# A change to a kernel

A Trainium2 kernel in raw Bass. Each change is traced through the code before it is run; then its result is given, and at the end why.

## The inputs

From the reference program:

~~~python
D_MODEL = 1024
BATCH = 1
SEQ = 2048
DEPTH = 1
EPS = 1e-6
HEAD_DIM = 64
GLA_HEADS = 4
GLA_DK = 48
GLA_DV = 96
GLA_WIDTH = GLA_HEADS * GLA_DV
GLA_GATE_RANK = 16
GLA_GATE_TEMP = 16.0
GLA_CHUNK = 64
LRU_WIDTH = 256
LRU_BLOCKS = 8
LRU_BLOCK = LRU_WIDTH // LRU_BLOCKS
LRU_C = 8.0
LRU_CONV = 4
SWA_HEADS = 6
SWA_WIDTH = SWA_HEADS * HEAD_DIM
DILATED_PATTERNS = ((128, 1), (512, 4), (2048, 16))
SWA_BLOCK = 128
ROPE_THETA = 500000.0
ROPE_DIM = HEAD_DIM // 4
MIX_WIDTH = GLA_WIDTH + LRU_WIDTH + SWA_WIDTH
FFN_DIM = 2816
FFN_CONV = 3
IN_SPLITS = (GLA_HEADS * GLA_DK, GLA_HEADS * GLA_DK, GLA_WIDTH, GLA_WIDTH, GLA_GATE_RANK,
             LRU_WIDTH, LRU_WIDTH, SWA_WIDTH, SWA_WIDTH, SWA_WIDTH)
IN_COLS = sum(IN_SPLITS)
kernel_name = 'hymba_style_gla_rglru_dilated_swa_trunk'
_drawn_inputs = setup_inputs
def setup_inputs(seed: int = 0) -> dict:
    key = jax.random.key(seed)
    ks = jax.random.split(key, 22)
    a0 = jax.random.uniform(ks[12], (DEPTH, LRU_WIDTH), jnp.float32, minval=0.9, maxval=0.999)
    a_base = a0 ** (1.0 / LRU_C)
    lru_lambda = jnp.log(a_base) - jnp.log1p(-a_base)
    return {
        'x': jax.random.normal(ks[0], (BATCH, SEQ, D_MODEL), jnp.float32),
        'norm_mix': _gain(ks[1], (DEPTH, D_MODEL)),
        'w_in': _normal(ks[2], (DEPTH, D_MODEL, IN_COLS), D_MODEL ** -0.5),
        'gla_w_gate': _normal(ks[3], (DEPTH, GLA_GATE_RANK, GLA_HEADS * GLA_DK), GLA_GATE_RANK ** -0.5),
        'gla_b_gate': _normal(ks[4], (DEPTH, GLA_HEADS * GLA_DK), 0.1),
        'gla_norm': _gain(ks[5], (DEPTH, GLA_DV)),
        'lru_conv_w': _normal(ks[6], (DEPTH, LRU_CONV, LRU_WIDTH), LRU_CONV ** -0.5),
        'lru_conv_b': _normal(ks[7], (DEPTH, LRU_WIDTH), 0.02),
        'lru_w_a': _normal(ks[8], (DEPTH, LRU_BLOCKS, LRU_BLOCK, LRU_BLOCK), LRU_BLOCK ** -0.5),
        'lru_b_a': _normal(ks[9], (DEPTH, LRU_WIDTH), 0.1),
        'lru_w_x': _normal(ks[10], (DEPTH, LRU_BLOCKS, LRU_BLOCK, LRU_BLOCK), LRU_BLOCK ** -0.5),
        'lru_b_x': _normal(ks[11], (DEPTH, LRU_WIDTH), 0.1),
        'lru_lambda': lru_lambda,
        'lru_norm': _gain(ks[13], (DEPTH, LRU_WIDTH)),
        'swa_norm': _gain(ks[14], (DEPTH, SWA_WIDTH)),
        'w_out': _normal(ks[15], (DEPTH, MIX_WIDTH, D_MODEL), MIX_WIDTH ** -0.5),
        'norm_ffn': _gain(ks[16], (DEPTH, D_MODEL)),
        'ffn_w_up': _normal(ks[17], (DEPTH, D_MODEL, 2 * FFN_DIM), D_MODEL ** -0.5),
        'ffn_conv_w': _normal(ks[18], (DEPTH, FFN_CONV, 2 * FFN_DIM), FFN_CONV ** -0.5),
        'ffn_conv_b': _normal(ks[19], (DEPTH, 2 * FFN_DIM), 0.02),
        'ffn_w_down': _normal(ks[20], (DEPTH, FFN_DIM, D_MODEL), FFN_DIM ** -0.5),
        'norm_final': _gain(ks[21], (D_MODEL,)),
    }
def setup_inputs(seed=0):
    import zlib
    import numpy as np
    out = dict(_drawn_inputs(seed))
    spreads = {}
    factors = {'gla_b_gate': 4.209, 'lru_b_a': 5.98, 'lru_b_x': 4.622, 'ffn_conv_b': 4.633}
    for name, (base, spread) in spreads.items():
        noise = np.random.default_rng([zlib.crc32(name.encode()), seed]).standard_normal(out[name].shape)
        drawn = base * np.exp(spread * noise) if base else spread * noise
        out[name] = __import__('jax').numpy.asarray(drawn.astype(out[name].dtype))
    for name, factor in factors.items():
        out[name] = (out[name] * factor).astype(out[name].dtype)
    return out
~~~

## The kernel

This version passes the check below. Parts that the changes do not touch are left out, as marked.

~~~python
from contextlib import ExitStack
import numpy as np
import concourse.bass as bass
from concourse import mybir
F32 = mybir.dt.float32
F32R = mybir.dt.float32r
BF16 = mybir.dt.bfloat16
ALU = mybir.AluOpType
ACT = mybir.ActivationFunctionType
AX = mybir.AxisListType
P = 128
D = 1024
KT = D // P
S = 2048
NB = 512
BLOCKS = S // NB
# ... lines 17 to 45 left out
def product(pe, out, w_hi, w_lo, x_hi, x_lo, x_ready=None):
# ... lines 47 to 50 left out
        pe.matmul(out, w_hi[k], x_hi[k], start=(k == 0), stop=False)
        pe.matmul(out, w_hi[k], x_lo[k], start=False, stop=False)
# ... lines 53 to 58 left out
        def sb(name, shape, dt=F32):
            return ctx.enter_context(nc.sbuf_tensor(name, shape, dt))
        def sem(name):
            used.append(nc.alloc_semaphore(name))
            return used[-1]
        x_hi = sb("ip_x_hi", [P, KT, S], F32R)
        x_lo = sb("ip_x_lo", [P, KT, S], F32R)
        w_hi = sb("ip_w_hi", [P, 2, KT, P], F32R)
        w_lo = sb("ip_w_lo", [P, 2, KT, P], F32R)
        w_raw = sb("ip_w_raw", [P, KT, P])
        staged = sb("ip_staged", [P, 2, NB])
        rstd = sb("ip_rstd", [P, S])
        MAP = 62464
        sb("front_map", [P, MAP // 4])
        gain = sb("ip_gain", [P, KT])
        ones = sb("ip_ones", [P, P])
        eps = sb("ip_eps", [P, 1])
        def placed(name, shape, offset, dt=F32):
            return nc.alloc_sbuf_tensor_at(name, shape, dt, offset=FRONT_ORIGIN + offset)
        x_in = placed("ip_x_in", [P, 2, KT, NB], 0)
        squares = placed("ip_squares", [P, 3, NB], 32768)
        total = placed("ip_total", [P, 2, 2, NB], 38912)
# ... lines 81 to 107 left out
        root = placed("lr_root", [P, LT, NB], 32768)
# ... lines 109 to 124 left out
        banks = [ctx.enter_context(nc.psum_tensor(f"ip_bank{i}", [P, NB], F32)) for i in range(8)]
# ... lines 126 to 133 left out
        square_ready = sem("ip_square_ready")
# ... lines 135 to 137 left out
        rstd_ready = sem("ip_rstd_ready")
        w_loaded = sem("ip_w_loaded")
        w_scaled = sem("ip_w_scaled")
        w_hi_ready = sem("ip_w_hi_ready")
        w_ready = sem("ip_w_ready")
        product_done = sem("ip_product_done")
        bank_free = sem("ip_bank_free")
        curved = sem("ip_curved")
        stored = [sem(f"ip_stored{i}") for i in range(2)]
# ... lines 147 to 214 left out
        def blk(b):
            return slice(b * NB, (b + 1) * NB)
# ... lines 217 to 852 left out
            def sum_squares(b):
                for odd in range(2):
                    pe.wait_ge(added[odd], KT // 2 * (b + 1))
                if b >= 2:
                    pe.wait_ge(bank_free, 8 + b - 1)
                elif b:
                    pe.wait_ge(std_ready, 1)
                for odd in range(2):
                    ins = pe.matmul(banks[SUM_BANK[b]][:, :], ones[:, :], total[:, b % 2, odd, :], start=(odd == 0),
                                    stop=(odd == 1))
                ins.then_inc(sum_done, 1)
# ... lines 864 to 978 left out
CW = HEADS * HD
# ... lines 980 to 991 left out
def dilated_attention(nc, proj_t, masks, ident, ident_bf, swa_gain, v_scratch, o_scratch, mix_t, w_down, s_t):
    with ExitStack() as ctx:
        used = []
        ctx.callback(free_semaphores, nc, used)
        def sb(name, shape, dt=F32):
            return ctx.enter_context(nc.sbuf_tensor("at_" + name, shape, dt))
        def sem(name):
            used.append(nc.alloc_semaphore("at_" + name))
            return used[-1]
# ... lines 1001 to 1004 left out
        gain = sb("gain", [P, GROUPS])
        eps = sb("eps", [P, 1])
# ... lines 1007 to 1017 left out
        squares = sb("squares", [P, CW])
# ... lines 1019 to 1022 left out
        def bank(name, n=1):
            return ctx.enter_context(nc.psum_tensor("at_" + name, [P, n * NB], F32))
# ... lines 1025 to 1058 left out
        stored = [sem(f"stored{i}") for i in range(2)]
# ... lines 1060 to 1063 left out
        rstd_ready = sem("rstd_ready")
# ... lines 1065 to 1070 left out
        def blk(b):
            return slice(b * NB, (b + 1) * NB)
# ... lines 1073 to 1549 left out
        lo = slice(head * HD, head * HD + rot // 2)
        hi = slice(head * HD + rot // 2, head * HD + rot)
# ... lines 1552 to 1565 left out
OUT_SLABS = KT // 2
HALVES = 2
HALF = S // HALVES
HB = HALF // NB
TAPS = 3
OC = KT // 2
# ... lines 1572 to 1579 stand in the diff
        def sb(name, shape, dt=F32):
            return ctx.enter_context(nc.sbuf_tensor("op_" + name, shape, dt))
# ... lines 1582 to 1601 stand in the diff
# ... lines 1602 to 1605 left out
        w_hi_ready = sem("w_hi_ready")
        w_ready = sem("w_ready")
        mix_loaded = [sem(f"mix_loaded{i}") for i in range(RING)]
        mix_hi_ready = sem("mix_hi_ready")
        mix_ready = sem("mix_ready")
        x_loaded = [sem(f"x_loaded{i}") for i in range(2)]
        product_done = sem("product_done")
        added = sem("added")
        square_ready = sem("square_ready")
        summed = sem("summed")
# ... lines 1616 to 1628 stand in the diff
        def _(sp):
# ... lines 1630 to 1637 left out
            def load_mix(b):
                for k in range(KT):
# ... lines 1640 to 1642 left out
                    if n >= RING:
# ... lines 1644 to 1655 stand in the diff
# ... lines 1656 to 1661 left out
            sp.dma_start(gain[:, :], norm_gain).then_inc(gain_in, 16)
            load_mix(1)
# ... lines 1664 to 1685 stand in the diff
                act.wait_ge(first_loaded, 16)
                act.activation(w_hi[:, :, 0:P], w_raw[:, 0, :, 0:P], ACT.Copy).then_inc(first_hi_ready, 1)
# ... lines 1688 to 1691 left out
            def high(b, ks):
                if b >= 2 and ks[0] == 0:
                    act.wait_ge(product_done, KT * (b - 1))
# ... lines 1695 to 1701 stand in the diff
                    act.wait_ge(added, n + 1)
# ... lines 1703 to 1708 stand in the diff
                act.wait_ge(std_ready, b + 1)
                act.activation(rstd[:, blk(b)], rstd[:, blk(b)], ACT.Exp, scale=-0.5).then_inc(rstd_ready, 1)
# ... lines 1711 to 1718 left out
            for b in range(BLOCKS):
                if b + 1 < BLOCKS:
                    high(b + 1, range(KT // 2))
                if b:
                    root(b - 1)
# ... lines 1724 to 1735 stand in the diff
                        ins = pool.tensor_tensor(total[:, b % 2, :], total[:, b % 2, :], squares[:, n % 2, :], ALU.add)
# ... lines 1737 to 1742 left out
        def _(dve):
# ... lines 1744 to 1748 left out
            def weights_low(n):
# ... lines 1750 to 1752 left out
                dve.tensor_tensor(w_lo[:, :, at], w_raw[:, n % 2, :, skip:], w_hi[:, :, at].bitcast(F32), ALU.subtract).then_inc(w_ready, 1)
# ... lines 1754 to 1760 stand in the diff
# ... lines 1761 to 1766 left out
            def norm(b, k):
                if b == 0 and k == 0:
# ... lines 1769 to 1775 stand in the diff
                first, second = xs[0], xs[1]
                if o == T1:
# ... lines 1778 to 1789 left out
                else:
                    if k == 0:
                        dve.wait_ge(h_stored[B10], 16)
# ... lines 1793 to 1798 stand in the diff
# ... lines 1799 to 1801 left out
# ... lines 1802 to 1814 stand in the diff
            def sum_squares(b):
                pe.wait_ge(summed, KT * (b + 1))
                if b:
                    pe.wait_ge(std_ready, b)
                pe.matmul(sum_bank[:, :], ones[:, :], total[:, b % 2, :], start=True, stop=True).then_inc(sum_done, 1)
            for b in range(BLOCKS):
                if b:
                    pe.wait_ge(mix_ready, KT * (b + 1))
                for m in range(KT):
# ... lines 1824 to 1830 left out
# ... lines 1831 to 1846 stand in the diff
        def sb(name, shape, dt=F32):
            return ctx.enter_context(nc.sbuf_tensor("ff_" + name, shape, dt))
# ... lines 1849 to 1855 stand in the diff
        MAP = 14 * TILE + RING * SLOT + 2 * 8192 + 4096 + 3 * 2048 + U_BYTES + 8192 + 8192 + 3 * 2048
# ... lines 1857 to 1887 stand in the diff
        ones = sb("ones", [P, P])
        eps = sb("eps", [P, 1])
        banks = [ctx.enter_context(nc.psum_tensor(f"ff_bank{i}", [P, NB], F32)) for i in range(8)]
        out_rstd = rstd[:, 0:HALF]
        total = rstd[:, HALF:S]
        consts_in = sem("consts_in")
# ... lines 1894 to 1907 stand in the diff
        product_done = sem("product_done")
# ... lines 1909 to 1923 left out
        d_hi_ready = sem("d_hi_ready")
        d_lo_ready = sem("d_lo_ready")
        down_done = sem("down_done")
# ... lines 1927 to 1930 left out
        square_ready = sem("square_ready")
# ... lines 1932 to 1935 left out
        rstd_ready = sem("rstd_ready")
# ... lines 1937 to 1940 left out
        DOWN = [("A11", "B11", 0, True), ("A12", "B21", 0, False), ("S2", "T2", 1, True), ("S1", "T1", 0, True),
                ("S3", "T3", 1, False), ("S4", "B22", 0, False), ("A22", "T4", 1, False)]
# ... lines 1943 to 1960 left out
        def slot(half, m):
            return (m + 5 * half) % RING
        def raw_number(half, n):
# ... lines 1964 to 1970 stand in the diff
            return slot(half, 3 + 2 * (n % 4))
# ... lines 1972 to 1983 left out
        def blk(b):
            return slice(b * NB, (b + 1) * NB)
# ... lines 1986 to 1988 left out
        def source(half, m):
            name, g = ORDER[m]
            if name in ("S1", "S2"):
                return s12[:, int(name[1]) - 1, :]
            return raw[:, g % 2, RAW_AT[name], :]
        NORM = [(B00, B00, 0, 0), (T3, "B01", 0, 1), (B11, B11, 1, 1), (B10, B10, 1, 0)]
# ... lines 1995 to 1999 left out
        def _(sp):
            def load_piece(half, i):
                at, _, kappa, b = NORM[i // KH]
# ... lines 2003 to 2010 stand in the diff
                    before, h = (g - 2, half) if g >= 2 else (g - 2 + PAIRS, half - 1)
# ... lines 2012 to 2021 stand in the diff
            def store_t(half, g):
                i, I = g // 2, KP * half + g // 2
# ... lines 2024 to 2056 left out
            def load_x(half, i):
# ... lines 2058 to 2066 left out
                sp.dma_start(x_of[b][:, k, :], x2_t[:, k, in_half(half, b)]).then_inc(x_in[2 * b + k // OC], 16)
            def store_out(half, b):
# ... lines 2069 to 2084 stand in the diff
                        store_out(0, 0)
# ... lines 2086 to 2109 left out
        def _(pool):
            def combine_b(o):
                for k in range(KH):
# ... lines 2113 to 2123 left out
                    else:
                        ins = pool.tensor_tensor(b_raw[:, T3, k, :], b_raw[:, B11, k, :], b_raw[:, T3, k, :], ALU.subtract)
                    ins.then_inc(t_ready, 1)
# ... lines 2127 to 2134 stand in the diff
                pool.tensor_tensor(s12[:, 0, :], raw[:, g % 2, 2, :], raw[:, g % 2, 3, :], ALU.add).then_inc(s_ready, 1)
                pool.wait_ge(s_ready, 4 * G + 1)
                if G:
                    pool.wait_ge(w_lo_ready, use_at(h, "S2", before) + 1)
                pool.tensor_tensor(s12[:, 1, :], s12[:, 0, :], raw[:, g % 2, 0, :], ALU.subtract).then_inc(s_ready, 1)
                pool.tensor_tensor(raw[:, g % 2, 2, :], raw[:, g % 2, 0, :], raw[:, g % 2, 2, :], ALU.subtract).then_inc(s_ready, 1)
# ... lines 2141 to 2180 left out
            def totals(half, ts):
                for t in ts:
# ... lines 2183 to 2185 left out
                    if t in (0, OC):
                        if half:
                            pool.wait_ge(sum_done, HB)
                        else:
                            pool.wait_ge(normed, 4 * KH)
                        pool.tensor_copy(total[:, blk(b)], squares[:, t % 2, :]).then_inc(totalled, 1)
# ... lines 2192 to 2201 stand in the diff
                    if half == 0 and g:
# ... lines 2203 to 2233 left out
        def _(act):
            def high_b(half, i):
# ... lines 2236 to 2238 left out
                elif o in NORM_AT:
                    if o == B11:
                        act.wait_ge(d_lo_ready, 2 * RAW_FIVE)
# ... lines 2242 to 2255 stand in the diff
                    act.wait_ge(product_done, USES * half + m - RING + 1)
                elif half:
                    j = slot(half, m)
                    if j < 3:
# ... lines 2260 to 2266 stand in the diff
                if G:
# ... lines 2268 to 2271 left out
            def tap(half, g, a):
                G = PAIRS * half + g
# ... lines 2274 to 2279 stand in the diff
                    I = G // 2
# ... lines 2281 to 2295 left out
            def high_step(half, n):
                N = STEPS * half + n
                act.wait_ge(d_in[raw_number(half, n)], 32 * loads_of(half, n))
                if n >= 4:
                    act.wait_ge(down_done, OC * (N - 3))
# ... lines 2301 to 2307 stand in the diff
                    act.wait_ge(down_done, down_count(half, KP - 1, o))
                    act.activation(e_down[:, o, :], banks[o][:, :], ACT.Copy).then_inc(e_down_ready, 1)
            def square(half, t):
# ... lines 2311 to 2314 left out
                    act.wait_ge(tail_summed, t - 3 * OC - 1)
# ... lines 2316 to 2321 stand in the diff
                    act.wait_ge(tail_summed, OC)
                else:
                    act.wait_ge(sum_done, n)
                act.activation(out_rstd[:, blk(b)], banks[SUM[b]][:, :], ACT.Ln, bias=eps[:, :], scale=1.0 / D).then_inc(std_ready, 1)
                act.wait_ge(std_ready, n)
# ... lines 2327 to 2345 stand in the diff
                    def high_next(i):
# ... lines 2347 to 2401 left out
        def _(dve):
            dve.memset(ones[:, :], 1.0).then_inc(consts_ready, 1)
            dve.memset(eps[:, :], EPS).then_inc(consts_ready, 1)
            def norm_b(i):
                slot, _, kappa, b = NORM[i // KH]
# ... lines 2407 to 2412 stand in the diff
                                         op0=ALU.mult, op1=ALU.mult).then_inc(normed, 1)
            def low_b(half, i):
                o, k = HI[i // KH], i % KH
                dve.wait_ge(b_hi_ready, 28 * half + 4 * HI_AT[o] + k + 1)
# ... lines 2417 to 2428 stand in the diff
                a, b = ((0, 0), (1, 1), (1, 0), (0, 1))[q]
# ... lines 2430 to 2467 left out
            def low_step(half, n):
# ... lines 2469 to 2475 stand in the diff
                at_start = OC * GROUPS_OF_DRAINS * half
# ... lines 2477 to 2485 left out
            def scale_out(half, b, tiles):
                dve.wait_ge(rstd_ready, HB * half + (1 if b else 2))
                for o in tiles:
                    at = x_of[b][:, o, :]
                    dve.scalar_tensor_tensor(out=at, in0=at, scalar=gain[:, 1, o:o + 1], in1=out_rstd[:, blk(b)],
# ... lines 2491 to 2503 stand in the diff
                    ahead = [LEAD + 7 * g + i for i in range(7)] if g + 1 < PAIRS else []
# ... lines 2505 to 2550 left out
        def _(pe):
            pe.wait_ge(consts_ready, 2)
            def multiply(half, m):
# ... lines 2554 to 2576 left out
                for k in range(KH):
# ... lines 2578 to 2584 stand in the diff
                N = STEPS * half + n
                q, i = divmod(n, KP)
                fresh = DOWN[q][3]
# ... lines 2588 to 2590 left out
                for o in range(OC):
# ... lines 2592 to 2597 left out
# ... lines 2598 to 2605 stand in the diff
                pe.matmul(banks[SUM[b]][:, :], ones[:, :], total[:, blk(b)], start=True, stop=True).then_inc(sum_done, 1)
# ... lines 2607 to 2612 stand in the diff
                    if n == 70:
# ... lines 2614 to 2628 left out
def program(nc, t, out_t):
# ... lines 2630 to 2632 left out
    mix_t = nc.dram_tensor("mix_t", [KT, P, S], F32, kind="Internal").ap()
    x2_t = nc.dram_tensor("x2_t", [P, KT, S], F32, kind="Internal").ap()
    h_t = nc.dram_tensor("h_t", [7, P, KH, NB], F32, kind="Internal").ap()
# ... lines 2636 to 2650 stand in the diff
# ... lines 2651 to 2684 left out
    conv = np.concatenate([a["ffn_conv_w"][0], a["ffn_conv_b"]])
# ... lines 2686 to 2691 left out
    out_t = nc.dram_tensor("out_t", [P, KT, S], F32, kind="ExternalOutput").ap()
# ... lines 2693 to 2695 left out
~~~

## The check

Each version is built for the chip and then run in the instruction-level simulator with its race detector on. The run must end, and the outputs must be finite and agree with the reference within bounds. A version can fail by a data race, a semaphore race, a deadlock, NaN or inf, wrong values, a read of memory that it has not written, or a refusal by the build. The simulator fills memory that was never written with NaN and refuses most reads of bytes that still belong to an earlier tile.

## Change 1, to the kernel above

~~~diff
--- before.py
+++ after.py
@@ -1572,8 +1572,11 @@
 KP = PAIRS // 2
 KH = KT // 2
 FFN_ORIGIN = 9344
+RING_SLOTS = 11
+AT_RING, AT_S, AT_B_HI, AT_RAW, AT_B_LO = 86048, 131104, 135200, 143392, 159776
+OP_SQUARES, OP_TOTAL, OP_MIX_EVEN, OP_W_RAW, OP_MIX_IN = 84000, 88096, 159776, 192544, 208928
 B00, T1, T2, B10, T3, T4, B11 = range(7)
-def output_projection(nc, mix_t, x_t, w_slabs, norm_gain, rstd, x2_t, h_t, origin):
+def output_projection(nc, mix_t, x_t, w_slabs, norm_gain, rstd, x2_t, h_t, origin, x2_stored, h_in, slab_in, slabs):
     with ExitStack() as ctx:
         used = []
         ctx.callback(free_semaphores, nc, used)
@@ -1582,20 +1585,31 @@
         def sem(name):
             used.append(nc.alloc_semaphore("op_" + name))
             return used[-1]
-        w_raw = sb("w_raw", [P, 2, KT, 2 * P])
-        x_third = nc.alloc_sbuf_tensor_at("op_x_third", [P, KT, NB], F32, offset=origin)
-        w_hi = sb("w_hi", [P, KT, D], F32R)
-        w_lo = sb("w_lo", [P, KT, D], F32R)
+        sb("map", [P, 217120 // 4])
+        def placed(name, shape, offset, dt=F32):
+            return nc.alloc_sbuf_tensor_at("op_" + name, shape, dt, offset=origin + offset)
         RING = 4
-        mix_in = sb("mix_in", [P, RING, NB])
-        mix_hi = sb("mix_hi", [P, 2, KT, NB], F32R)
-        mix_lo = sb("mix_lo", [P, 2, KT, NB], F32R)
-        x = sb("x", [P, 2, KT, NB])
-        squares = sb("squares", [P, 2, NB])
-        total = sb("total", [P, 2, NB])
-        ones = sb("ones", [P, P])
-        eps = sb("eps", [P, 1])
-        gain = sb("gain", [P, KT])
+        w_hi = placed("w_hi", [P, KT, D], 0, F32R)
+        w_lo = placed("w_lo", [P, KT, D], 32768, F32R)
+        x_first = placed("x_first", [P, KT, NB], 67616)
+        squares = placed("squares", [P, 2, NB], OP_SQUARES)
+        total = placed("total", [P, 2, NB], OP_TOTAL)
+        mix_odd = [placed(f"mix_odd_{name}", [P, KT, NB], 92192 + 16384 * i, F32R) for i, name in enumerate(("hi", "lo"))]
+        h_raw = placed("h_raw", [P, 7, KH, NB], AT_B_LO)
+        h_hi = placed("h_hi", [P, KH, NB], AT_B_HI, F32R)
+        h_lo = placed("h_lo", [P, KH, NB], AT_B_LO, F32R)
+        slab = placed("slab", [P, 2, 4, KH * P], AT_RAW)
+        slab_sums = placed("slab_sums", [P, 2, KH * P], AT_S)
+        slot = placed("slot", [P, 2, KH * P], AT_RING + (RING_SLOTS - 1) * 2 * KH * P * 4, F32R)
+        ones = placed("ones", [P, P], 124960)
+        eps = placed("eps", [P, 1], 125472)
+        gain = placed("gain", [P, KT], 125504)
+        x_second = placed("x_second", [P, KT, NB], 127008)
+        x_third = placed("x_third", [P, KT, NB], 143392)
+        mix_even = [placed(f"mix_even_{name}", [P, KT, NB], OP_MIX_EVEN + 16384 * i, F32R) for i, name in enumerate(("hi", "lo"))]
+        mix_hi, mix_lo = (mix_even[0], mix_odd[0]), (mix_even[1], mix_odd[1])
+        w_raw = placed("w_raw", [P, 2, KT, 2 * P], OP_W_RAW)
+        mix_in = placed("mix_in", [P, RING, NB], OP_MIX_IN)
         banks = [ctx.enter_context(nc.psum_tensor(f"op_bank{i}", [P, NB], F32)) for i in range(4)]
         sum_bank = ctx.enter_context(nc.psum_tensor("op_sum_bank", [P, NB], F32))
         consts_ready = sem("consts_ready")
@@ -1616,13 +1630,14 @@
         sum_done = sem("sum_done")
         std_ready = sem("std_ready")
         rstd_ready = sem("rstd_ready")
-        stored = sem("stored")
         gain_in = sem("gain_in")
         normed = sem("normed")
         t_ready = sem("t_ready")
+        slab_summed = sem("slab_summed")
+        h_hi_ready = sem("h_hi_ready")
         h_stored = [sem(f"h_stored{o}") for o in range(7)]
         block = ctx.enter_context(nc.Block())
-        xs = [x[:, 0, :, :], x[:, 1, :, :], x_third[:, :, :], x[:, 0, :, :]]
+        xs = [x_first[:, :, :], x_second[:, :, :], x_third[:, :, :], x_first[:, :, :]]
         def blk(b):
             return slice(b * NB, (b + 1) * NB)
         @block.sync
@@ -1644,12 +1659,23 @@
                         sp.wait_ge(mix_ready, n - RING + 1)
                     sp.dma_start(mix_in[:, n % RING, :], mix_t[k, :, blk(b)]).then_inc(mix_loaded[n % RING], 16)
             def load_x(b):
-                if b == 2:
-                    sp.wait_ge(w_ready, OUT_SLABS)
                 if b == 3:
                     sp.wait_ge(h_stored[T1], 16)
                     sp.wait_ge(h_stored[T4], 16)
                 sp.dma_start(xs[b], x_t[:, :, blk(b)]).then_inc(x_loaded[b % 2], 16)
+            def load_first_of_ffn():
+                sp.wait_ge(product_done, KT * 3)
+                for o in (B00, T1, T2, B10, T3, T4, B11):
+                    sp.wait_ge(h_stored[o], 16)
+                    if o == T3:
+                        sp.wait_ge(w_ready, OUT_SLABS)
+                    if o == B11:
+                        sp.wait_ge(mix_ready, KT * BLOCKS)
+                    sp.dma_start(h_raw[:, o, :, :], h_t[o]).then_inc(h_in[o], 16)
+                sp.wait_ge(x2_stored, 16 * 3)
+                sp.wait_ge(square_ready, KT * 3)
+                for g in range(2):
+                    sp.dma_start(slab[:, g, :, :], slabs[g]).then_inc(slab_in[g], 16)
             def store_h(o, at, done, count):
                 sp.wait_ge(done, count)
                 sp.dma_start(h_t[o], at).then_inc(h_stored[o], 16)
@@ -1664,22 +1690,21 @@
             load_x(2)
             for b in range(BLOCKS):
                 sp.wait_ge(added, KT * (b + 1))
-                sp.dma_start(x2_t[:, :, blk(b)], xs[b]).then_inc(stored, 16)
+                sp.dma_start(x2_t[:, :, blk(b)], xs[b]).then_inc(x2_stored, 16)
                 if b == 0:
                     load_mix(2)
                 if b == 1:
-                    store_h(B00, x[:, 0, 0:KH, :], normed, KH)
-                    store_h(B10, x[:, 0, KH:, :], normed, KT)
+                    store_h(B00, xs[0][:, 0:KH, :], normed, KH)
+                    store_h(B10, xs[0][:, KH:, :], normed, KT)
                     load_mix(3)
-                    store_h(B11, x[:, 1, KH:, :], normed, 2 * KT)
-                    store_h(T1, x[:, 0, 0:KH, :], t_ready, KH)
-                    store_h(T3, x[:, 1, 0:KH, :], t_ready, 2 * KH)
-                    store_h(T2, x[:, 1, KH:, :], t_ready, 3 * KH)
-                    store_h(T4, x[:, 0, KH:, :], t_ready, 4 * KH)
+                    store_h(B11, xs[1][:, KH:, :], normed, 2 * KT)
+                    store_h(T1, xs[0][:, 0:KH, :], t_ready, KH)
+                    store_h(T3, xs[1][:, 0:KH, :], t_ready, 2 * KH)
+                    store_h(T2, xs[1][:, KH:, :], t_ready, 3 * KH)
+                    store_h(T4, xs[0][:, KH:, :], t_ready, 4 * KH)
                     load_x(3)
-            sp.wait_ge(stored, 16 * BLOCKS)
-            for o in range(7):
-                sp.wait_ge(h_stored[o], 16)
+                if b == 2:
+                    load_first_of_ffn()
         @block.scalar
         def _(act):
             def first_high():
@@ -1695,7 +1720,7 @@
                 for k in ks:
                     n = KT * b + k
                     act.wait_ge(mix_loaded[n % RING], 16 * (n // RING + 1))
-                    act.activation(mix_hi[:, b % 2, k, :], mix_in[:, n % RING, :], ACT.Copy).then_inc(mix_hi_ready, 1)
+                    act.activation(mix_hi[b % 2][:, k, :], mix_in[:, n % RING, :], ACT.Copy).then_inc(mix_hi_ready, 1)
             def square(b):
                 for k in range(KT):
                     n = KT * b + k
@@ -1703,6 +1728,14 @@
                     if n >= 2:
                         act.wait_ge(summed, n - 1)
                     act.activation(squares[:, n % 2, :], xs[b][:, k, :], ACT.Square).then_inc(square_ready, 1)
+                    if b == BLOCKS - 1 and k == 4:
+                        high_first_of_ffn()
+            def high_first_of_ffn():
+                act.wait_ge(h_in[B00], 16)
+                for i in range(KH):
+                    act.activation(h_hi[:, i, :], h_raw[:, B00, i, :], ACT.Copy).then_inc(h_hi_ready, 1)
+                act.wait_ge(slab_in[0], 16)
+                act.activation(slot[:, 0, :], slab[:, 0, 0, :], ACT.Copy).then_inc(h_hi_ready, 1)
             def root(b):
                 act.wait_ge(sum_done, b + 1)
                 act.activation(rstd[:, blk(b)], sum_bank[:, :], ACT.Ln, bias=eps[:, :], scale=1.0 / D).then_inc(std_ready, 1)
@@ -1724,12 +1757,19 @@
                 if b + 1 < BLOCKS:
                     high(b + 1, range(KT // 2, KT))
                 square(b)
-            root(BLOCKS - 1)
         @block.gpsimd
         def _(pool):
+            def sums_of_first_slab():
+                pool.wait_ge(slab_in[0], 16)
+                pool.tensor_tensor(slab_sums[:, 0, :], slab[:, 0, 2, :], slab[:, 0, 3, :], ALU.add).then_inc(slab_summed, 1)
+                pool.wait_ge(slab_summed, 1)
+                pool.tensor_tensor(slab_sums[:, 1, :], slab_sums[:, 0, :], slab[:, 0, 0, :], ALU.subtract)
+                pool.tensor_tensor(slab[:, 0, 2, :], slab[:, 0, 0, :], slab[:, 0, 2, :], ALU.subtract)
             for b in range(BLOCKS):
-                for k in range(KT):
+                for k in range(KT if b + 1 < BLOCKS else KT - 1):
                     n = KT * b + k
+                    if n == KT * BLOCKS - 3:
+                        sums_of_first_slab()
                     pool.wait_ge(square_ready, n + 1)
                     if k:
                         pool.wait_ge(summed, n)
@@ -1754,7 +1794,7 @@
             def low(b, k):
                 n = KT * b + k
                 dve.wait_ge(mix_hi_ready, n + 1)
-                dve.tensor_tensor(mix_lo[:, b % 2, k, :], mix_in[:, n % RING, :], mix_hi[:, b % 2, k, :].bitcast(F32),
+                dve.tensor_tensor(mix_lo[b % 2][:, k, :], mix_in[:, n % RING, :], mix_hi[b % 2][:, k, :].bitcast(F32),
                                   ALU.subtract).then_inc(mix_ready, 1)
             first_low()
             low(0, 0)
@@ -1769,7 +1809,7 @@
                     dve.wait_ge(gain_in, 16)
                 if k == 0:
                     dve.wait_ge(rstd_ready, b + 1)
-                    dve.wait_ge(stored, 16 * (b + 1))
+                    dve.wait_ge(x2_stored, 16 * (b + 1))
                 dve.scalar_tensor_tensor(out=xs[b][:, k, :], in0=xs[b][:, k, :], scalar=gain[:, k:k + 1], in1=rstd[:, blk(b)],
                                          op0=ALU.mult, op1=ALU.mult).then_inc(normed, 1)
             def combine(o, k):
@@ -1793,6 +1833,12 @@
                     dve.wait_ge(t_ready, 2 * KH + k + 1)
                     ins = dve.tensor_tensor(first[:, KH + k, :], first[:, KH + k, :], second[:, KH + k, :], ALU.subtract)
                 ins.then_inc(t_ready, 1)
+            def low_first_of_ffn():
+                for i in range(KH):
+                    dve.wait_ge(h_hi_ready, i + 1)
+                    dve.tensor_tensor(h_lo[:, i, :], h_raw[:, B00, i, :], h_hi[:, i, :].bitcast(F32), ALU.subtract)
+                dve.wait_ge(h_hi_ready, KH + 1)
+                dve.tensor_tensor(slot[:, 1, :], slab[:, 0, 0, :], slot[:, 0, :].bitcast(F32), ALU.subtract)
             for b in range(BLOCKS):
                 dve.wait_ge(x_loaded[b % 2], 16 * (b // 2 + 1))
                 for m in range(KT):
@@ -1802,13 +1848,14 @@
                     dve.wait_ge(product_done, n + 1)
                     at = xs[b][:, m, :]
                     dve.tensor_tensor(at, banks[n % 4][:, :], at, ALU.add).then_inc(added, 1)
+                    if b == BLOCKS - 1 and m == 5:
+                        low_first_of_ffn()
                     if b in (1, 2) and m in (3, 4):
                         for k in range(KH * (m - 3), KH * (m - 2)):
                             norm(b - 1, k)
                     if b == 2 and m in (4, 5, 6, 7):
                         for k in range(KH):
                             combine((T1, T3, T2, T4)[m - 4], k)
-            dve.wait_ge(rstd_ready, BLOCKS)
         @block.tensor
         def _(pe):
             pe.wait_ge(consts_ready, 2)
@@ -1831,16 +1878,15 @@
                     cols = slice(m * P, (m + 1) * P)
                     product(pe, banks[n % 4][:, :],
                             [w_hi[:, k, cols] for k in range(KT)], [w_lo[:, k, cols] for k in range(KT)],
-                            [mix_hi[:, b % 2, k, :] for k in range(KT)], [mix_lo[:, b % 2, k, :] for k in range(KT)],
+                            [mix_hi[b % 2][:, k, :] for k in range(KT)], [mix_lo[b % 2][:, k, :] for k in range(KT)],
                             (mix_ready,) if n == 0 else None).then_inc(product_done, 1)
                     if b and m == 0:
                         sum_squares(b - 1)
-            sum_squares(BLOCKS - 1)
 def three_passes(pe, out, w_hi, w_lo, x_hi, x_lo, first, last, resumed=False):
     pe.matmul(out, w_hi, x_hi, start=first, stop=False, skip_group_check=resumed)
     pe.matmul(out, w_hi, x_lo, start=False, stop=False, skip_group_check=resumed)
     return pe.matmul(out, w_lo, x_hi, start=False, stop=last, skip_group_check=resumed)
-def conv_ffn(nc, x2_t, h_t, slabs, w_down, conv, gains, rstd, a_t, s_t, t_t, out_t, origin):
+def conv_ffn(nc, x2_t, h_t, slabs, w_down, conv, gains, rstd, a_t, s_t, t_t, out_t, origin, x2_stored, h_in, slab_in):
     with ExitStack() as ctx:
         used = []
         ctx.callback(free_semaphores, nc, used)
@@ -1849,7 +1895,7 @@
         def sem(name):
             used.append(nc.alloc_semaphore("ff_" + name))
             return used[-1]
-        RING = 11
+        RING = RING_SLOTS
         SLOT = 2 * KH * P * 4
         TILE = KH * NB * 4
         U_BYTES = 2 * (TAPS - 1 + HALF) * 4 + 16
@@ -1857,31 +1903,30 @@
         sb("map", [P, MAP // 4])
         def placed(name, shape, offset, dt=F32):
             return nc.alloc_sbuf_tensor_at("ff_" + name, shape, dt, offset=origin + offset)
-        at_b_lo = 7 * TILE
-        at_ring = 14 * TILE
-        at_raw = at_ring + RING * SLOT
-        at_s = at_raw + 2 * 8192
-        at_e = at_s + 4096
+        at_e = 6 * TILE
         at_u = at_e + 3 * 2048
         at_y = at_u + U_BYTES
         at_sums = at_y + 8192
         at_t = at_sums + 8192
-        b_hi = placed("b_hi", [P, 7, KH, NB], 0, F32R)
-        b_lo = placed("b_lo", [P, 7, KH, NB], at_b_lo, F32R)
-        b_raw = placed("b_raw", [P, 7, KH, NB], at_b_lo)
-        ring = placed("ring", [P, RING, 2, KH * P], at_ring, F32R)
-        raw = placed("raw", [P, 2, 4, KH * P], at_raw)
-        s12 = placed("s12", [P, 2, KH * P], at_s)
+        b_hi = [placed("b_hi_first", [P, KH, NB], AT_B_HI, F32R)]
+        b_hi += [placed(f"b_hi{o}", [P, KH, NB], (o - 1) * TILE, F32R) for o in range(1, 7)]
+        b_lo = placed("b_lo", [P, 7, KH, NB], AT_B_LO, F32R)
+        b_raw = placed("b_raw", [P, 7, KH, NB], AT_B_LO)
+        ring = [placed(f"ring{j}", [P, 2, KH * P], AT_RING + (RING - 1 - j) * SLOT, F32R) for j in range(RING)]
+        raw = placed("raw", [P, 2, 4, KH * P], AT_RAW)
+        s12 = placed("s12", [P, 2, KH * P], AT_S)
+        op_squares = placed("op_squares", [P, 2, NB], OP_SQUARES)
+        op_total = placed("op_total", [P, 2, NB], OP_TOTAL)
         e = placed("e", [P, 3, NB], at_e)
         u = placed("u", [P, 2, TAPS - 1 + HALF], at_u)
         y_gate = placed("y_gate", [P, HALF], at_y)
         y_val = placed("y_val", [P, HALF], at_y + 4096)
         t_sum = placed("t_sum", [P, 3, NB], at_t)
-        raw_ring = placed("raw_ring", [P, RING, 2, KH * P], at_ring)
+        raw_ring = [placed(f"raw_ring{j}", [P, 2, KH * P], AT_RING + (RING - 1 - j) * SLOT) for j in range(RING)]
         x_of = [placed("x_first", [P, KT, NB], at_t + 3 * 2048 - KT * 2048), placed("x_second", [P, KT, NB], at_e)]
         squares = placed("squares", [P, 2, NB], at_e + KT * 2048)
-        spare = placed("spare", [P, 2, 2, KH * P], 6 * KH * NB * 4)
-        e_down = placed("e_down", [P, OC, NB], at_raw + 8192)
+        spare = placed("spare", [P, 2, 2, KH * P], 5 * TILE)
+        e_down = placed("e_down", [P, OC, NB], AT_RAW + 8192)
         conv_all = sb("conv_all", [P, PAIRS, 2, TAPS + 1])
         halo = sb("halo", [P, PAIRS, 2, TAPS - 1])
         gain = sb("gain", [P, 2, KT])
@@ -1894,14 +1939,14 @@
         gain_in = sem("gain_in")
         consts_ready = sem("consts_ready")
         halo_zeroed = sem("halo_zeroed")
-        h_in = [sem(f"h_in{o}") for o in range(7)]
+        op_sum_done = sem("op_sum_done")
+        op_std_ready = sem("op_std_ready")
+        op_rstd_ready = sem("op_rstd_ready")
         x2_in = [sem(f"x2_in{i}") for i in range(4)]
         normed = sem("normed")
         t_ready = sem("t_ready")
         b_hi_ready = sem("b_hi_ready")
         b_lo_ready = sem("b_lo_ready")
-        first_in = sem("first_in")
-        slab_in = [sem(f"slab_in{i}") for i in range(2)]
         s_ready = sem("s_ready")
         w_hi_ready = sem("w_hi_ready")
         w_lo_ready = sem("w_lo_ready")
@@ -1964,7 +2009,7 @@
             return n % 5 if half or n < RAW_FIVE else (n - RAW_FIVE) % 3
         def raw_at(half, n, i):
             r = raw_number(half, n)
-            return raw_ring[:, slot(half, r), i, :] if r < 3 else spare[:, r - 3, i, :]
+            return raw_ring[slot(half, r)][:, i, :] if r < 3 else spare[:, r - 3, i, :]
         def raw_before(half, n):
             return [m for m in range(n) if raw_number(half, m) == raw_number(half, n)][-1]
         def act_slot(half, n):
@@ -2003,8 +2048,6 @@
                 if i == 0:
                     sp.wait_ge(product_done, USES * half)
                 sp.dma_start(b_raw[:, at, i % KH, :], x2_t[:, kappa * KH + i % KH, in_half(half, b)]).then_inc(x2_in[i // KH], 16)
-            def load_h(o):
-                sp.dma_start(b_raw[:, o, :, :], h_t[o]).then_inc(h_in[o], 16)
             def load_slab(half, g):
                 G = PAIRS * half + g
                 if G >= 2:
@@ -2012,10 +2055,7 @@
                     sp.wait_ge(w_lo_ready, use_at(h, "S4", before) + 1)
                 if half and g == 1:
                     sp.wait_ge(e_added, 3 * OC)
-                if G == 0:
-                    sp.dma_start(raw[:, 0, 1:4, :], slabs[0, :, 1:4, :]).then_inc(slab_in[0], 16)
-                else:
-                    sp.dma_start(raw[:, g % 2, :, :], slabs[g]).then_inc(slab_in[g % 2], 16)
+                sp.dma_start(raw[:, g % 2, :, :], slabs[g]).then_inc(slab_in[g % 2], 16)
             def store_a(half, g):
                 sp.wait_ge(gated, PAIRS * half + g + 1)
                 sp.dma_start(a_t[g, :, half * HALF:(half + 1) * HALF], y_val[:, :]).then_inc(a_stored, 16)
@@ -2069,16 +2109,9 @@
                 for o in range(0, KT, OC):
                     sp.wait_ge(out_ready, 2 * KT * half + (0 if b else KT) + o + OC)
                     sp.dma_start(out_t[:, o:o + OC, in_half(half, b)], x_of[b][:, o:o + OC, :]).then_inc(out_stored[b], 16)
-            sp.dma_start(raw[:, 0, 0, :], slabs[0, :, 0, :]).then_inc(first_in, 16)
-            load_h(B00)
-            load_slab(0, 0)
-            for o in (T1, T2, B10):
-                load_h(o)
-            load_slab(0, 1)
-            for o in (T3, T4, B11):
-                load_h(o)
             sp.dma_start(conv_all[:, :, :, :], conv).then_inc(consts_in, 16)
             sp.dma_start(gain[:, :, :], gains).then_inc(gain_in, 16)
+            sp.wait_ge(x2_stored, 16 * BLOCKS)
             for half in range(HALVES):
                 for g in range(PAIRS):
                     if half and g == 1:
@@ -2127,8 +2160,6 @@
             def sums_of_slab(half, g):
                 G = PAIRS * half + g
                 pool.wait_ge(slab_in[g % 2], 16 * (PAIRS // 2 * half + g // 2 + 1))
-                if G == 0:
-                    pool.wait_ge(first_in, 16)
                 if G:
                     before, h = (g - 1, half) if g else (PAIRS - 1, half - 1)
                     pool.wait_ge(w_lo_ready, use_at(h, "S1", before) + 1)
@@ -2192,10 +2223,10 @@
                     else:
                         pool.wait_ge(totalled, n)
                         pool.tensor_tensor(total[:, blk(b)], total[:, blk(b)], squares[:, t % 2, :], ALU.add).then_inc(totalled, 1)
+            pool.sem_inc(s_ready, 3)
             pool.memset(u[:, :, 0:TAPS - 1], 0.0).then_inc(halo_zeroed, 1)
             for half in range(HALVES):
                 if half == 0:
-                    sums_of_slab(0, 0)
                     last_sum_of_slab(0, 0)
                     sums_of_slab(0, 1)
                 for g in range(PAIRS):
@@ -2242,14 +2273,12 @@
                     act.wait_ge(normed, 4 * NORM_AT[o] + k + 1)
                 else:
                     act.wait_ge(t_ready, 4 * T_AT[o] + k + 1)
-                act.activation(b_hi[:, o, k, :], b_raw[:, o, k, :], ACT.Copy).then_inc(b_hi_ready, 1)
+                act.activation(b_hi[o][:, k, :], b_raw[:, o, k, :], ACT.Copy).then_inc(b_hi_ready, 1)
             def high_w(half, m):
                 name, g = ORDER[m]
                 G = PAIRS * half + g
                 if name[0] == "S":
                     act.wait_ge(s_ready, 4 * G + int(name[1]))
-                elif G == 0 and name == "A00":
-                    act.wait_ge(first_in, 16)
                 else:
                     act.wait_ge(slab_in[g % 2], 16 * (PAIRS // 2 * half + g // 2 + 1))
                 if m >= RING:
@@ -2260,7 +2289,7 @@
                         act.wait_ge(d_lo_ready, 2 * STEPS)
                     else:
                         act.wait_ge(down_done, OC * (STEPS - 4 + ((j - 3) // 2 - STEPS) % 4 + 1))
-                act.activation(ring[:, slot(half, m), 0, :], source(half, m), ACT.Copy).then_inc(w_hi_ready, 1)
+                act.activation(ring[slot(half, m)][:, 0, :], source(half, m), ACT.Copy).then_inc(w_hi_ready, 1)
             def keep(half, g, i):
                 G = PAIRS * half + g
                 act.wait_ge(product_done, use_at(half, ("A00", "S2", "S3")[i], g) + 1)
@@ -2274,6 +2303,8 @@
                 act.wait_ge(moved, 4 * G + (3 if a else 4))
                 if G:
                     act.wait_ge(gated, G) if a else act.wait_ge(a_stored, 16 * G)
+                if G == 0 and a == 0:
+                    act.wait_ge(x2_stored, 16 * BLOCKS)
                 if G and a == 0:
                     act.wait_ge(t_made, t_count(G - 1))
                 if G and a == 0 and G % 2:
@@ -2301,7 +2332,7 @@
                 else:
                     act.wait_ge(product_done, USES * half + 148 + 2 * n)
                 for i, to in enumerate((act_slot(half, n), weight_slot(half, n))):
-                    act.activation(ring[:, to, 0, :], raw_at(half, n, i), ACT.Copy).then_inc(d_hi_ready, 1)
+                    act.activation(ring[to][:, 0, :], raw_at(half, n, i), ACT.Copy).then_inc(d_hi_ready, 1)
             def keep_first_product(half):
                 act.wait_ge(w_lo_ready, USES * (half + 1))
                 for o in range(OC):
@@ -2316,6 +2347,12 @@
                 elif n >= 2:
                     act.wait_ge(totalled, n - 1)
                 act.activation(squares[:, t % 2, :], x_of[b][:, o, :], ACT.Square).then_inc(square_ready, 1)
+            def root_of_projection():
+                at = rstd[:, (BLOCKS - 1) * NB:]
+                act.wait_ge(op_sum_done, 1)
+                act.activation(at, banks[3][:, :], ACT.Ln, bias=eps[:, :], scale=1.0 / D).then_inc(op_std_ready, 1)
+                act.wait_ge(op_std_ready, 1)
+                act.activation(at, at, ACT.Exp, scale=-0.5).then_inc(op_rstd_ready, 1)
             def root(half, b):
                 n = HB * half + (1 if b else 2)
                 if half and b == 0:
@@ -2327,19 +2364,19 @@
                 act.activation(out_rstd[:, blk(b)], out_rstd[:, blk(b)], ACT.Exp, scale=-0.5).then_inc(rstd_ready, 1)
             for half in range(HALVES):
                 if half == 0:
-                    for i in range(7):
-                        if i == 0:
-                            high_w(0, 0)
+                    act.sem_inc(b_hi_ready, KH)
+                    act.sem_inc(w_hi_ready, 1)
+                    for i in range(1, 7):
+                        high_w(0, i)
                         for k in range(KH):
                             high_b(0, KH * i + k)
-                        if i:
-                            high_w(0, i)
                     act.wait_ge(consts_ready, 2)
                     act.wait_ge(consts_in, 16)
                     keep(0, 0, 0)
                     keep(0, 0, 1)
                     high_w(0, 7)
                     high_w(0, 8)
+                    root_of_projection()
                 for g in range(PAIRS):
                     ahead = [LEAD + 7 * g + i for i in range(7)] if g + 1 < PAIRS else []
                     ahead = [m for m in ahead if m < USES]
@@ -2407,6 +2444,7 @@
                 k = i % KH
                 if i == 0:
                     dve.wait_ge(gain_in, 16)
+                    dve.wait_ge(op_rstd_ready, 1)
                 dve.wait_ge(x2_in[i // KH], 16 * KH)
                 at = b_raw[:, slot, k, :]
                 dve.scalar_tensor_tensor(out=at, in0=at, scalar=gain[:, 0, kappa * KH + k:kappa * KH + k + 1], in1=rstd[:, in_half(1, b)],
@@ -2417,12 +2455,12 @@
                 if half:
                     reader = {B00: T1, T1: T2, T2: T4, B10: T4, T3: T3, T4: T4, B11: T3}[o]
                     dve.wait_ge(t_ready, 4 * T_AT[reader] + k + 1)
-                dve.tensor_tensor(b_lo[:, o, k, :], b_raw[:, o, k, :], b_hi[:, o, k, :].bitcast(F32), ALU.subtract).then_inc(b_lo_ready, 1)
+                dve.tensor_tensor(b_lo[:, o, k, :], b_raw[:, o, k, :], b_hi[o][:, k, :].bitcast(F32), ALU.subtract).then_inc(b_lo_ready, 1)
             def low_w(half, m):
                 M = USES * half + m
                 dve.wait_ge(w_hi_ready, M + 1)
                 at = slot(half, m)
-                dve.tensor_tensor(ring[:, at, 1, :], source(half, m), ring[:, at, 0, :].bitcast(F32),
+                dve.tensor_tensor(ring[at][:, 1, :], source(half, m), ring[at][:, 0, :].bitcast(F32),
                                   ALU.subtract).then_inc(w_lo_ready, 1)
             def move(half, g, q):
                 G = PAIRS * half + g
@@ -2469,7 +2507,7 @@
                 N = STEPS * half + n
                 for i, to in enumerate((act_slot(half, n), weight_slot(half, n))):
                     dve.wait_ge(d_hi_ready, 2 * N + i + 1)
-                    dve.tensor_tensor(ring[:, to, 1, :], raw_at(half, n, i), ring[:, to, 0, :].bitcast(F32),
+                    dve.tensor_tensor(ring[to][:, 1, :], raw_at(half, n, i), ring[to][:, 0, :].bitcast(F32),
                                       ALU.subtract).then_inc(d_lo_ready, 1)
             def drain(half, d):
                 q, b, o = DRAINS[d]
@@ -2491,13 +2529,12 @@
                                              op0=ALU.mult, op1=ALU.mult).then_inc(out_ready, 1)
             for half in range(HALVES):
                 if half == 0:
-                    for o in range(7):
-                        if o == 0:
-                            low_w(0, 0)
+                    dve.sem_inc(b_lo_ready, KH)
+                    dve.sem_inc(w_lo_ready, 1)
+                    for o in range(1, 7):
+                        low_w(0, o)
                         for i in range(4 * o, 4 * o + 4):
                             low_b(0, i)
-                        if o:
-                            low_w(0, o)
                     for m in range(7, LEAD):
                         low_w(0, m)
                 for g in range(PAIRS):
@@ -2578,7 +2615,7 @@
                     if g == 0:
                         pe.wait_ge(b_lo_ready, 28 * half + 4 * HI_AT[o] + k + 1)
                     cols = slice(k * P, (k + 1) * P)
-                    ins = three_passes(pe, out, ring[:, at, 0, cols], ring[:, at, 1, cols], b_hi[:, o, k, :], b_lo[:, o, k, :],
+                    ins = three_passes(pe, out, ring[at][:, 0, cols], ring[at][:, 1, cols], b_hi[o][:, k, :], b_lo[:, o, k, :],
                                        first and k == 0, k == KH - 1, not first)
                 ins.then_inc(product_done, 1)
             def down(half, n):
@@ -2598,8 +2635,8 @@
                     elif i == 0:
                         pe.wait_ge(drained, OC * (GROUPS_OF_DRAINS * half + q - 3) + o + 1)
                     cols = slice(o * P, (o + 1) * P)
-                    three_passes(pe, banks[OC * DOWN[q][2] + o][:, :], ring[:, weights, 0, cols], ring[:, weights, 1, cols],
-                                 ring[:, acts, 0, :], ring[:, acts, 1, :], fresh and i == 0, i == KP - 1, not fresh).then_inc(down_done, 1)
+                    three_passes(pe, banks[OC * DOWN[q][2] + o][:, :], ring[weights][:, 0, cols], ring[weights][:, 1, cols],
+                                 ring[acts][:, 0, :], ring[acts][:, 1, :], fresh and i == 0, i == KP - 1, not fresh).then_inc(down_done, 1)
             def sum_squares(half, b):
                 pe.wait_ge(drained, OC * GROUPS_OF_DRAINS * half + OC * (5 - b) + SUM[b] % OC + 1)
                 pe.wait_ge(totalled, 4 * OC * half + OC * (4 - b))
@@ -2607,6 +2644,9 @@
             for half in range(HALVES):
                 for m in range(USES):
                     multiply(half, m)
+                    if half == 0 and m == 0:
+                        pe.matmul(banks[3][:, :], ones[:, :], op_total[:, 1, :], start=True, stop=False)
+                        pe.matmul(banks[3][:, :], ones[:, :], op_squares[:, 1, :], start=False, stop=True).then_inc(op_sum_done, 1)
                     if half and m == 2:
                         sum_squares(0, 0)
                 for n in range(STEPS):
@@ -2636,15 +2676,23 @@
     a_t = nc.dram_tensor("a_t", [PAIRS, P, S], F32, kind="Internal").ap()
     s_t = nc.dram_tensor("s_t", [KP, P, 4, OC * P], F32, kind="Internal").ap()
     t_t = nc.dram_tensor("t_t", [4, KP, P, HALVES * NB], F32, kind="Internal").ap()
+    across = []
+    def sem(name):
+        across.append(nc.alloc_semaphore(name))
+        return across[-1]
+    h_in = [sem(f"ff_h_in{o}") for o in range(7)]
+    slab_in = [sem(f"ff_slab_in{i}") for i in range(2)]
+    x2_stored = sem("op_x2_stored")
     with ExitStack() as ctx:
         ctx.enter_context(nc.sbuf_tensor("pad_to_1k", [P, 224], F32))
         mixer_front(nc, t["x_t"], t["norm_mix"], t["w_in"], t["rope"], proj_t, t["gla_w_gate"], t["gla_b_gate"], t["starts"], t["causal"], t["ident"],
                     t["gla_norm"], t["lru"], t["lru_w"], mix_t)
         dilated_attention(nc, proj_t, t["masks"].bitcast(BF16), t["ident"], t["ident_bf"].bitcast(BF16), t["swa_norm"], v_scratch, o_scratch, mix_t, t["w_down"], s_t)
     with ExitStack() as ctx:
+        ctx.callback(free_semaphores, nc, across)
         rstd = ctx.enter_context(nc.sbuf_tensor("ffn_rstd", [P, S], F32))
-        output_projection(nc, mix_t, t["x_t"], t["w_out"], t["gains"][:, 0, :], rstd, x2_t, h_t, FFN_ORIGIN)
-        conv_ffn(nc, x2_t, h_t, t["slabs"], t["w_down"], t["conv"], t["gains"], rstd, a_t, s_t, t_t, out_t, FFN_ORIGIN)
+        output_projection(nc, mix_t, t["x_t"], t["w_out"], t["gains"][:, 0, :], rstd, x2_t, h_t, FFN_ORIGIN, x2_stored, h_in, slab_in, t["slabs"])
+        conv_ffn(nc, x2_t, h_t, t["slabs"], t["w_down"], t["conv"], t["gains"], rstd, a_t, s_t, t_t, out_t, FFN_ORIGIN, x2_stored, h_in, slab_in)
 def pad_heads(w):
     out = np.zeros(w.shape[:-1] + (GP * P,), np.float32)
     for h in range(GH):
~~~

### Trace

1. Hunks in order:
- Constants: map offsets AT_*, OP_*.
- `output_projection`: tensors placed by hand in a 217120-byte map; `mix_hi`/`mix_lo` become even/odd pairs; new `h_raw`, `h_hi`, `h_lo`, `slab`, `slab_sums`, `slot`; semaphores `slab_summed`, `h_hi_ready`; `stored` becomes shared `x2_stored`.
- SP: `load_first_of_ffn`; end waits removed.
- ACT: `high_first_of_ffn`; last root removed.
- Pool: `sums_of_first_slab`, last square not summed.
- DVE: `low_first_of_ffn`, end wait removed. PE: `sum_squares(3)` removed.
- `conv_ffn`: re-placed map, reversed ring as a list, `b_hi` as a list, `sem_inc` for work already done, `root_of_projection` on `banks[3]`, waits on `x2_stored`.
- `program`: ten shared semaphores.

2. Space. Old MAP = 114688+45056+16384+4096+6144+8224+8192+8192+6144 = 217120. The new `map` has that size at the same origin, so it ends where the map of the passing `conv_ffn` does.

3. Map of `conv_ffn`: `b_hi1..6` 0–49152, e to 55296, u to 63520, y to 71712, sums to 79904, t to 86048 = AT_RING; ring to 131104 = AT_S; to 135200 = AT_B_HI; to 143392 = AT_RAW; to 159776 = AT_B_LO; to 217120. Each constant matches. `spare` at 40960 still aliases `b_hi[6]`.

4. Map of the projection: w_hi 0, w_lo 32768–65536, x_first 67616–84000, squares –88096, total –92192, mix_odd –124960, ones –125472, gain –125536, x_second 127008–143392, x_third –159776, mix_even –192544, w_raw –208928, mix_in –217120. No live pair overlaps at the start. The dropped `w_ready` wait for `load_x(2)` protected the old alias of `x_third` with `w_raw`; that alias is gone.

5. Handoff addresses: `slot` = 86048+10*4096 = 127008, and `ring[0]` = the same. `h_hi` is `b_hi[0]`, `h_lo` is `b_lo[:, 0]`, `slab` is `raw`, `slab_sums` is `s12`. All agree.

6. Do the h loads overwrite live data? B00, T1, T2 and B10 cover 159776–192544, which is mix_even. `product_done >= 24` covers blocks 0 to 2, and block 3 uses mix_odd. T3 and T4 cover w_raw, behind `w_ready >= 4`. B11 covers mix_in, behind `mix_ready >= 32`; each low follows its high. Each load waits for its `h_stored[o]`, so the DRAM read is ordered. Slabs cover x_third, behind `x2_stored >= 48` and `square_ready >= 24`. These close.

7. x_second is overwritten by `slot` and `slab_sums` after `slab_in[0]`. SP issues that load after all seven `h_stored` waits, so these close. `h_hi` (135200–143392) is x_second's upper half and needs only `h_in[B00]`. Is the T2 store, whose source is `xs[1][:, KH:, :]`, finished? SP waited for `h_stored[T1]` and `h_stored[T4]` in `load_x(3)`, and `h_stored[B00]`, but `h_stored[T2]` comes only after B00's load has been issued. ACT's `added >= 29` depends on `load_x(3)`, hence on T4, not on T2's own count.

8. T2 and T4 leave on the same SP queue, T2 first, with equal shapes over 128 partitions, so both use all 16 engines. The Trainium skill's DMA page says that same-queue completion does not order writes, but that when a later descriptor on one queue of one engine completes, an earlier one has finished reading. T4's full 16 therefore shows that T2's SBUF source has been read on every engine. The hazard is write-after-read on that source only, so it closes on the chip. A detector that requires T2's own semaphore would still report it; this remains the thin spot.

9. Progress at block 3. `added` 29 lets ACT write square n=28 after `summed >= 27`, then run `high_first_of_ffn`. DVE enters `low_first_of_ffn` after m=5 (`added` 30) and waits for `h_hi_ready` 1..5, all from ACT. Pool at n=29 waits for `slab_in[0]`, then `square_ready >= 30`. SP reaches the slabs using only block 2 events and `mix_ready` 32, whose inputs were issued by `load_mix(3)`. No cycle appears.

10. Sum of the last block: pool runs k=0..6 into `total[:, 1, :]`; ACT's n=31 goes to `squares[:, 1, :]` after `summed >= 30`, and pool's read of n=29 gave `summed` 30. PE adds ones×total[1] and ones×squares[1], all eight tiles once. Both operands are fp32 in SBUF and the output is one bank.

11. Those bytes in `conv_ffn`: op_squares[1] is 86048–88096, in ring[10]; op_total[1] is 90144–92192, in ring[9]. ACT writes slots 1..8 first, then `root_of_projection` waits for `op_sum_done`, and only then come m=9 and m=10. Slot 8 starts at 94240, outside both.

12. `banks[3]`: PE writes it after multiply(0, 0) and ACT reads it after `op_sum_done`. Whether a later multiply writes bank 3 is in lines left out. Any multiply with m>=9 is ordered by its weight coming from ACT after the root; for m=1..8 the printed lines do not decide.

13. x2 store of block 3 reads 67616–84000 past the block. `y_val` starts at 67616; ACT's tap with a=0 waits for `x2_stored >= 64`. `y_gate` ends at 67616. SP waits for 64 before its main loop. Counts of `x2_stored` do not mix: 16 is waited for before `added` 16, 32 before `added` 24, and 48 before store 3 is issued.

14. `sem_inc` values: b_hi/b_lo 4, w_hi/w_lo 1, s_ready 3, replacing exactly the skipped 4 copies, 1 weight and 3 sums. Loops then start at i=1, and ACT and DVE orders match (weight i, then b tiles i). `last_sum_of_slab` brings s_ready to 4.

15. Work at the block end without a semaphore of its own (h_lo, slot[1], slab_sums[1], slab[2]) or with an increment that nobody waits for (last square, last add into `total`) relies on the Block boundary to complete it. Its code is not printed. The loop back-edge barrier is described as drain plus wait, which favours completion.

16. rstd: block 3 is produced in `conv_ffn`, and its reader `norm_b` waits for `op_rstd_ready >= 1`. `eps` is covered by `consts_ready >= 2`.

17. Semaphores: ten are now live during the mixer as well; the count there cannot be formed from the printed lines.

18. Weighing: addresses, counts and progress close. The riskiest new access is ACT's write of `h_hi` over T2's source, closed by `sp.wait_ge(h_stored[T4], 16)` with same-queue read completion. If anything fails, a data race there or on bank 3 comes first. The forecast is a pass with moderate confidence.

Verdict before the run: it passes the check (chance of passing: 58 in 100).

### Result

The version read memory that it had not written, or went out of bounds.

~~~text
RuntimeError: Attempt to read data for sbuf tensor ff_s12_13020 (id: 133) accessed memory that's potentially conflicting with
  - op_slab_sums_11516 (line 1590, 
~~~

## Trying a fix

The message, cut after `line 1590,`, refuses a read through `ff_s12` of bytes held by `op_slab_sums`. Pool writes both sums through `slab_sums` at AT_S = 131104; `conv_ffn` places `s12` there, skips `sums_of_slab(0, 0)` and never writes those bytes before reading them. Equal addresses do not transfer ownership between tensor names. Change 1's hunks placing the `ff_` twins set this off. The same slip stands at `raw`, `b_raw[:, 1:7]`, `b_hi[0]`, `b_lo[:, 0]`, `ring[0]`, `op_squares` and `op_total`, all read across the boundary. A repair must read each through the tensor that wrote it. Returning the projection's handles does so without copying or refilling, which would undo the overlap. `h_lo` takes the seven-tile shape so that `b_lo` indexing stays.

~~~diff
--- before.py
+++ after.py
@@ -1598,5 +1598,5 @@
         h_raw = placed("h_raw", [P, 7, KH, NB], AT_B_LO)
         h_hi = placed("h_hi", [P, KH, NB], AT_B_HI, F32R)
-        h_lo = placed("h_lo", [P, KH, NB], AT_B_LO, F32R)
+        h_lo = placed("h_lo", [P, 7, KH, NB], AT_B_LO, F32R)
         slab = placed("slab", [P, 2, 4, KH * P], AT_RAW)
         slab_sums = placed("slab_sums", [P, 2, KH * P], AT_S)
@@ -1837,5 +1837,5 @@
                 for i in range(KH):
                     dve.wait_ge(h_hi_ready, i + 1)
-                    dve.tensor_tensor(h_lo[:, i, :], h_raw[:, B00, i, :], h_hi[:, i, :].bitcast(F32), ALU.subtract)
+                    dve.tensor_tensor(h_lo[:, B00, i, :], h_raw[:, B00, i, :], h_hi[:, i, :].bitcast(F32), ALU.subtract)
                 dve.wait_ge(h_hi_ready, KH + 1)
                 dve.tensor_tensor(slot[:, 1, :], slab[:, 0, 0, :], slot[:, 0, :].bitcast(F32), ALU.subtract)
@@ -1883,9 +1883,10 @@
                     if b and m == 0:
                         sum_squares(b - 1)
+    return h_raw, h_lo, h_hi, slot, slab, slab_sums, squares, total
 def three_passes(pe, out, w_hi, w_lo, x_hi, x_lo, first, last, resumed=False):
     pe.matmul(out, w_hi, x_hi, start=first, stop=False, skip_group_check=resumed)
     pe.matmul(out, w_hi, x_lo, start=False, stop=False, skip_group_check=resumed)
     return pe.matmul(out, w_lo, x_hi, start=False, stop=last, skip_group_check=resumed)
-def conv_ffn(nc, x2_t, h_t, slabs, w_down, conv, gains, rstd, a_t, s_t, t_t, out_t, origin, x2_stored, h_in, slab_in):
+def conv_ffn(nc, x2_t, h_t, slabs, w_down, conv, gains, rstd, a_t, s_t, t_t, out_t, origin, x2_stored, h_in, slab_in, handed):
     with ExitStack() as ctx:
         used = []
@@ -1909,13 +1910,9 @@
         at_sums = at_y + 8192
         at_t = at_sums + 8192
-        b_hi = [placed("b_hi_first", [P, KH, NB], AT_B_HI, F32R)]
+        b_raw, b_lo, handed_b_hi, handed_slot, raw, s12, op_squares, op_total = handed
+        b_hi = [handed_b_hi]
         b_hi += [placed(f"b_hi{o}", [P, KH, NB], (o - 1) * TILE, F32R) for o in range(1, 7)]
-        b_lo = placed("b_lo", [P, 7, KH, NB], AT_B_LO, F32R)
-        b_raw = placed("b_raw", [P, 7, KH, NB], AT_B_LO)
-        ring = [placed(f"ring{j}", [P, 2, KH * P], AT_RING + (RING - 1 - j) * SLOT, F32R) for j in range(RING)]
-        raw = placed("raw", [P, 2, 4, KH * P], AT_RAW)
-        s12 = placed("s12", [P, 2, KH * P], AT_S)
-        op_squares = placed("op_squares", [P, 2, NB], OP_SQUARES)
-        op_total = placed("op_total", [P, 2, NB], OP_TOTAL)
+        ring = [handed_slot]
+        ring += [placed(f"ring{j}", [P, 2, KH * P], AT_RING + (RING - 1 - j) * SLOT, F32R) for j in range(1, RING)]
         e = placed("e", [P, 3, NB], at_e)
         u = placed("u", [P, 2, TAPS - 1 + HALF], at_u)
@@ -2692,6 +2689,6 @@
         ctx.callback(free_semaphores, nc, across)
         rstd = ctx.enter_context(nc.sbuf_tensor("ffn_rstd", [P, S], F32))
-        output_projection(nc, mix_t, t["x_t"], t["w_out"], t["gains"][:, 0, :], rstd, x2_t, h_t, FFN_ORIGIN, x2_stored, h_in, slab_in, t["slabs"])
-        conv_ffn(nc, x2_t, h_t, t["slabs"], t["w_down"], t["conv"], t["gains"], rstd, a_t, s_t, t_t, out_t, FFN_ORIGIN, x2_stored, h_in, slab_in)
+        handed = output_projection(nc, mix_t, t["x_t"], t["w_out"], t["gains"][:, 0, :], rstd, x2_t, h_t, FFN_ORIGIN, x2_stored, h_in, slab_in, t["slabs"])
+        conv_ffn(nc, x2_t, h_t, t["slabs"], t["w_down"], t["conv"], t["gains"], rstd, a_t, s_t, t_t, out_t, FFN_ORIGIN, x2_stored, h_in, slab_in, handed)
 def pad_heads(w):
     out = np.zeros(w.shape[:-1] + (GP * P,), np.float32)
~~~

Every value carried over the boundary is now read through the handle that wrote it, at unchanged addresses, so the refused read should disappear together with its seven relatives. No byte or semaphore count changes. The handles come from fixed-offset allocations, which likely outlive the first function's stack. Faults hidden so far may show, such as bank 3 during the early multiplies. These keep the forecast only moderately above even. Chance of passing: 66 in 100.

The patched version passed the check.

The run confirms the shared handles; it tested no replaced tensor alone, and the patched version was not run on a chip. Engines, addresses and waits are as before, and `b_lo[:, B00]` names the bytes that `h_lo` had. The program does the same work and the check falls quiet, since only the bookkeeping of names was wrong. Nothing is given up: the early loads and copies stay. No further place shows in the printed lines.

## Why change 1 failed

The rule comes from the check's own statement: most reads are refused where the bytes still belong to an earlier tensor, even if the reading tensor was placed at the same address. Before the change, `sums_of_slab(0, 0)`, the loads and the copies in `conv_ffn` wrote its tensors under the names that read them, and the last sum of squares was read in `output_projection`, where it was written.

The printed code gives both names the same bytes, so a chip would read the intended sums, provided that the Pool writes are complete at the Block boundary, whose code is not printed.

The trace in hindsight. Step 5 took equal addresses as enough for a handoff and ended "All agree". Step 11 did the same for `op_squares` and `op_total`, and step 14 accepted `sem_inc` as the stand-in for skipped writes because the counts matched.

No step asked under which name the bytes were written. The diff shows it: `placed` adds "op_" in one function and "ff_" in the other, and the check says that most reads of bytes still belonging to an earlier tile are refused. Those lines were enough to forecast this failure. Step 18 forecast a pass on addresses, counts and progress, and ranked a data race as the first thing to fail.

Step 8 called the source of the T2 store the thin spot. The patched version keeps those waits and passed, so this detector did not report it. Bank 3 in step 12 is also unchanged and drew no report. The offsets recounted in steps 3 to 5 hold.

To carry over. When a change makes code read bytes that earlier code wrote, whether semaphore increments, DMA semaphores or a block boundary order the two, check that writer and reader use the same tensor object. Equal hand-placed addresses do not satisfy this simulator.
